# A change to a kernel

A Trainium2 kernel in raw Bass. Each change is traced through the code before it is run; then its result is given, and at the end why.

## The inputs

From the reference program:

~~~python
D_MODEL = 1024
BATCH = 1
SEQ = 512
DEPTH = 2
CHUNK = 64
N_A_LAYERS = DEPTH // 2
N_B_LAYERS = DEPTH - N_A_LAYERS
A_HEADS = 8
A_KEY_DIM = 128
A_VAL_DIM = D_MODEL // A_HEADS
A_FORGET_DIM = A_HEADS * A_KEY_DIM
A_IN_DIM = 2 * A_FORGET_DIM + 2 * D_MODEL
B_HEADS = 16
B_HEAD_DIM = D_MODEL // B_HEADS
B_DIM = B_HEADS * B_HEAD_DIM
B_PAST_CHUNKS = 8
B_BAND = (B_PAST_CHUNKS + 1) * CHUNK
REL_CLIP = 256
N_REL = REL_CLIP + CHUNK
FFN_DIM = -(-8 * D_MODEL // (3 * 256)) * 256
NORM_EPS = 1e-6
N_MOD = 6
MASK_VALUE = -1e30
MIN_FORGET = 1e-30
DEPTH_2 = 1
D_INNER = D_MODEL
M_WIDTH = D_INNER // 2
M_HEADS = 4
M_HEAD_DIM = M_WIDTH // M_HEADS
H_WIDTH = D_INNER - M_WIDTH
H_GROUPS = 8
HYENA_ORDER = 2
N_DIR = 2
CHUNK_2 = 128
FILTER_EMB = 33
FILTER_HIDDEN = 64
N_SIN = 3
DECAY_TARGET = 1e-2
FAST_DECAY_PCT = 0.3
SLOW_DECAY_PCT = 1.5
D_FF = 4 * D_MODEL
N_GATE = 2 * N_DIR * M_HEADS
EPS = 1e-6
OFF_MQ = 0
OFF_MK = OFF_MQ + M_WIDTH
OFF_HV = OFF_MK + M_WIDTH
def setup_inputs(seed=0):
    out = dict(first_inputs(seed))
    for name, value in second_inputs(seed + 1).items():
        if name != "x":
            out[name + "_2"] = value
    return out
def setup_inputs(seed=0):
    import zlib
    import numpy as np
    out = dict(_drawn_inputs(seed))
    spreads = {}
    factors = {'norm_mix': 6.774,
     'norm_ffn': 4.657,
     'a_out_norm': 7.838,
     'kv_norm': 8.0,
     'b_rel_bias': 2.927}
    for name, (base, spread) in spreads.items():
        noise = np.random.default_rng([zlib.crc32(name.encode()), seed]).standard_normal(out[name].shape)
        drawn = base * np.exp(spread * noise) if base else spread * noise
        out[name] = __import__('jax').numpy.asarray(drawn.astype(out[name].dtype))
    for name, factor in factors.items():
        out[name] = (out[name] * factor).astype(out[name].dtype)
    return out
~~~

## The kernel

This version passes the check below. Parts that the changes do not touch are left out, as marked.

~~~python
import itertools
import math
from contextlib import ExitStack
import concourse.bass as bass
from concourse import mybir
F32 = mybir.dt.float32
F32R = mybir.dt.float32r
I8 = mybir.dt.int8
ALU = mybir.AluOpType
ACT = mybir.ActivationFunctionType
AX = mybir.AxisListType
P = 128
# ... lines 13 to 16 left out
SLOT = 2048
# ... lines 18 to 49 left out
M_DIRECT = 8
M_HOOKED = 12
M_POOLED = M_DIRECT + M_HOOKED
# ... lines 53 to 55 left out
def plan_stream():
# ... lines 57 to 82 left out
    w("kk", 4, 1)
# ... lines 84 to 93 left out
    for g in range(MLP_G + 1):
        if g < MLP_G:
            one("mi", g)
        if g:
            one("mout", g - 1)
# ... lines 99 to 106 left out
def plan_heads():
    at = {}
    for h in range(A_HEADS):
# ... lines 110 to 113 left out
        for later, kind in ((2, "columns"), (3, "diagonal"), (4, "spread"), (6, "result")):
# ... lines 115 to 122 left out
W_AT, W_LIST, M_BEFORE = {}, [], []
for _s in STREAM:
    if _s[0] == "W":
        W_AT[_s[1:]] = len(W_LIST)
# ... lines 127 to 129 left out
RING_ITEMS = []
# ... lines 131 to 135 left out
W_STREAM = [s for s, item in enumerate(RING_ITEMS) if item[0] == "W"]
M_STREAM = [s for s, item in enumerate(RING_ITEMS) if item[0] == "M"]
NW = len(W_LIST)
NM = len(M_BEFORE)
NVMOD = NM // 4
(SH1_0, SC1_0, G1_0, SH2_0, SC2_0, G2_0, KSH, KSC, SH1_1, SC1_1, G1_1, SH2_1, SC2_1, G2_1) = range(14)
SCALES = {SC1_0: (0, "norm_mix0"), SC2_0: (1, "norm_ffn0"), KSC: (2, "kv_norm"), SC1_1: (3, "norm_mix1"), SC2_1: (4, "norm_ffn1")}
MODS_MIX0, MODS_GATE0, MODS_FFN0, MODS_OUT0, MODS_KV, MODS_ALL = range(6)
MOD_POINTS = [(M_DIRECT, 2), (14, 3), (M_POOLED, 5), (24, 6), (40, 10), (NM, NVMOD)]
M_NORM0 = range(14, M_POOLED)
M_NORMKV = range(40, 52)
assert MOD_POINTS[MODS_GATE0][0] == M_NORM0[0] and MOD_POINTS[MODS_KV][0] == M_NORMKV[0]
assert sum(b <= W_AT[("fo0", 0)] - 1 for b in M_BEFORE) == 24
assert sum(b <= W_AT[("kk", 0)] for b in M_BEFORE) == 52
M_INLINE = [m for m in range(NM) if m >= M_DIRECT and m not in M_NORM0 and m not in M_NORMKV]
FORWARD = [("a", 0), ("a", 1), ("b", 0), ("b", 1), ("a", 2), ("b", 2), ("a", 3), ("b", 3)]
RING, PREV = [], []
for _w, _item in enumerate(W_LIST):
    RING.append(0 if _w == 0 else RING[-1] if _item[0] == "dft" and _item[1] >= 2 else 1 - RING[-1])
    PREV.append(max((x for x in range(_w) if RING[x] == RING[_w]), default=None))
# ... lines 156 to 161 left out
def plan_outputs():
    first, ready, frees, used = {}, [], [], {}
    places, before, last = [], [], {}
    count = {"act": 0, "dve": 0}
    events = [0]
    def out(label, n, who, share=1, slots=(), banks=None):
        first.setdefault(label, len(ready))
        for i in range(n):
# ... lines 170 to 177 left out
            if slots and (i + 1) % (n // len(slots)) == 0:
                used[W_AT[slots[(i + 1) // (n // len(slots)) - 1]]] = events[0]
    def part(slot):
        events[0] += 1
        used[W_AT[slot]] = events[0]
# ... lines 183 to 208 left out
    out("kk", 8, "act", slots=[("kk", i) for i in range(4)])
# ... lines 210 to 218 left out
    out("mv", 4, "act", slots=[("mv", 1)])
    out("mo", 4, "dve", slots=[("mo", 0), ("mo", 1)], banks=(1,))
    out("h2", 12, "dve", slots=[("h2", i) for i in range(6)])
    for o in (0, 1):
        for table, f in FORWARD:
            out(f"f{table}{o}_{f}", 1, "act" if table == "a" else "dve", slots=[("dft", 2 * o + 1)] if (table, f) == ("b", 3) else ())
        if o:
            part(("dft", 0))
        out(f"iy{o}", 4, "dve", slots=[("dft", 2 * o + 2)], banks=(4, 5, 6, 7))
    out("wo2", 8, "dve", slots=[("wo2", i) for i in range(4)])
    for g in range(MLP_G + 1):
        if g < MLP_G:
            out(f"mi{g}", 2, "dve", 1, [("mi", g)])
        if g:
# ... lines 233 to 238 stand in the diff
    return ("dve", NLEV * h + i + 1) if i < NLEV else ("act", (GRAM_PER_HEAD - NLEV) * h + i - NLEV + 1)
PAIRS = B_HEADS // 2
NORM = {"mix0": 0, "ffn0": 9, "kv": 10, "ffn1": 11, "final": 12, "post2": 13, "mlp_post2": 14}
MAIN = {"mix0": 0, "ffn0": 1, "kv": 2, "ffn1": 3, "final": 4, "post2": 5, "mlp_pre2": 6, "mlp_post2": 7}
SUMMED = {name: 8 if name in ("mix0", "final", "mlp_pre2") else 6 for name in MAIN}
ADDS = {name: sum(SUMMED[x] for x in MAIN if MAIN[x] < MAIN[name]) for name in MAIN}
U_SPEC, U_MIX0, U_YA, U_FFN0, U_KV, U_MIX1, U_O, U_FFN1, U_PRE2 = 0, 8, 16, 24, 32, 40, 48, 52, 60
U_Y = [68, 76]
U_MIX2, U_MLP = 84, 88
G_SPEC, G_FFN0, G_O, G_FFN1 = 0, 8, 8 + FFN_CH, 12 + FFN_CH
G_Z = [12 + 2 * FFN_CH, 16 + 2 * FFN_CH]
G_M = 20 + 2 * FFN_CH
G_MLP = 24 + 2 * FFN_CH
NG = 4
MRING = 6
MLP_SUM = 5
FROM_NORM = {"mix0": 0, "ffn0": 8, "kv": 16, "mix1": 24, "ffn1": 32}
def build(nc, A, stop=None):
    hi_ring, raw_ring = 2, 3
    ctx = ExitStack()
    with ctx:
        def sb(name, shape, dt=F32):
            return ctx.enter_context(nc.sbuf_tensor(name, shape, dt))
        def sem(name):
            return ctx.enter_context(nc.semaphore(name))
        bank = [ctx.enter_context(nc.psum_tensor(f"bank{i}", [P, SEQ], F32)) for i in range(8)]
        raw = [sb(f"raw{i}", [P, SLOT]) for i in range(raw_ring)]
        w_hi = [sb(f"w_hi{i}", [P, SLOT], F32R) for i in range(hi_ring)]
        w_lo = [sb(f"w_lo{i}", [P, SLOT], F32R) for i in range(hi_ring)]
# ... lines 268 to 295 left out
        class Arena:
            def __init__(self, at=0):
                self.at = at
            def __call__(self, words):
                a = self.at
                self.at += words
                assert self.at <= pool_words, self.at
                return pool[:, a:a + words]
        def view(ap, *dims):
            letters = "abcd"[:len(dims)]
            return ap.rearrange(f"p ({' '.join(letters)}) -> p {' '.join(letters)}", **dict(zip(letters, dims)))
# ... lines 307 to 338 left out
        m_buf = [pool[:, a:a + SLOT] for a in (4096, 6144, 12288)]
        Facc = view(ar(KC * SEQ), KC, SEQ)
        m_kept = [pool[:, 8192 + 256 * x:8192 + 256 * (x + 1)] for x in range(len(M_NORMKV))]
# ... lines 342 to 370 left out
        gf = scr[:, 2:4, :]
        gt = scr[:, 4:6, :]
        gs = scr[:, 6:8, :]
        m_sum = scr[:, 4:6, :]
        m_sq = [scr[:, x, :] for x in (0, 1, 4, 5)]
        m_off = [[0, 512, 896, 1152], [0, 128, 384, 768]]
        ar = Arena(M_HEADS * SEQ)
        h_tok = [view(ar(TB * HW), TB, HW) for _ in range(3)]
        h_A = view(ar(TB * HW), TB, HW)
        h_kA = view(ar(2 * HW), 2, HW)
        h_kB = view(ar(2 * HW), 2, HW)
        h_r = ar(32)
        h_m = ar(32)
        h_t = scr[:, 0:6, :]
# ... lines 385 to 390 stand in the diff
        free = {"act": sem("out_free_act"), "dve": sem("out_free_dve")}
        gfree = {"act": sem("gram_free_act"), "dve": sem("gram_free_dve")}
        gram_ready = sem("gram_ready")
        vec_in, filt_in, x_in, mask_in, rel_in0, rel_in1, m_in = (
            sem(x) for x in ("vec_in", "filt_in", "x_in", "mask_in", "rel_in0", "rel_in1", "m_in"))
        rel_in = [rel_in0, rel_in1]
        rel_ready, mask_ready, taps_in = sem("rel_ready"), sem("mask_ready"), sem("taps_in")
        m_scaled = sem("m_scaled")
        mod_in = [sem(f"mod_in{x}") for x in range(3)]
        w4_in, row_done, row_out = sem("w4_in"), sem("row_done"), sem("row_out")
        const_ready = sem("const_ready")
        cact_ready, lb_d, lb_e, lb_ready = sem("cact_ready"), sem("lb_d"), sem("lb_e"), sem("lb_ready")
        h_upd, sq_done, sq_add = sem("h_upd"), sem("sq_done"), sem("sq_add")
        n_col, n_root, n_rec, n_bc = (sem(x) for x in ("n_col", "n_root", "n_rec", "n_bc"))
        u_t, u_h, u_l = sem("u_t"), sem("u_h"), sem("u_l")
        g_h, g_l = sem("g_h"), sem("g_l")
        vlink, plink = sem("vlink"), sem("plink")
        f_red, f_sin, tap_done, f_ws = sem("f_red"), sem("f_sin"), sem("tap_done"), sem("f_ws")
        f_dup, f_pairs, f_w4s = sem("f_dup"), sem("f_pairs"), sem("f_w4s")
        spec_ev = sem("spec_ev")
        spec_out = [sem(f"spec_out{x}") for x in range(4)]
        a_keys, a_qf, a_lvl, a_os, a_yd, a_gated = (sem(x) for x in ("a_keys", "a_qf", "a_lvl", "a_os", "a_yd", "a_gated"))
        sg_done = sem("sg_done")
        at_s, at_sc, at_mx, at_e, at_p, at_tr, at_pt, at_v = (
            sem(x) for x in ("at_s", "at_sc", "at_mx", "at_e", "at_p", "at_tr", "at_pt", "at_v"))
        cv_y, cv_q, tr_done, tr_ev = (sem(x) for x in ("cv_y", "cv_q", "tr_done", "tr_ev"))
        ml_sum = sem("ml_sum")
        mg_q, mg_e, mg_l, mg_rows, mg_tr, mg_cc, mg_em = (
            sem(x) for x in ("mg_q", "mg_e", "mg_l", "mg_rows", "mg_tr", "mg_cc", "mg_em"))
        ml_mb, ml_a, ml_w, ml_m, ml_s, ml_p, ml_num, ml_nev, ml_den, ml_rd, ml_bc, ml_h, ml_sq, ml_bf = (
            sem(x) for x in ("ml_mb", "ml_a", "ml_w", "ml_m", "ml_s", "ml_p", "ml_num", "ml_nev", "ml_den", "ml_rd",
                             "ml_bc", "ml_h", "ml_sq", "ml_bf"))
        ml_g = sem("ml_g")
        ml_col, ml_root, ml_rec, ml_nbc, ml_y = (sem(x) for x in ("ml_col", "ml_root", "ml_rec", "ml_nbc", "ml_y"))
        sp_in = [sem("sp_in0"), sem("sp_in1")]
        hy_y, hy_sq, hy_rs, hy_rt, hy_n, hy_tr, hy_yf = (
            sem(x) for x in ("hy_y", "hy_sq", "hy_rs", "hy_rt", "hy_n", "hy_tr", "hy_yf"))
        out_done = sem("out_done")
        p_col, p_mean, p_sq = (sem(x) for x in ("p_col", "p_mean", "p_sq"))
        fg_ready, p2_q, p2_rt, p2_rep, cv_d, og_done, mg_b = (
            sem(x) for x in ("fg_ready", "p2_q", "p2_rt", "p2_rep", "cv_d", "og_done", "mg_b"))
# ... lines 432 to 438 left out
        def partial(m):
            return m_kept[m - M_NORMKV[0]] if m in M_NORMKV else macc[:, m % MRING, :]
        def taken_before(m):
            return max((x for x in range(m) if x not in M_NORMKV and x % MRING == m % MRING), default=-1) + 1
        def summed(m):
            return (m_hooked, M_STEPPED.index(m) + 1) if m < M_POOLED else (m_pooled, m - M_POOLED + 1)
# ... lines 445 to 447 left out
        def used(label, i):
            return USED[W_AT[(label, i)]]
        def released(n):
# ... lines 451 to 456 left out
            return u_t, FROM_NORM["mix1" if name == "kv" else name] + 8
        def finished(name, c):
            first = {"ffn0": "wo0", "kv": f"fo0_{FFN_G - 1}", "ffn1": "wo1", "final": f"fo1_{FFN_G - 1}", "post2": "wo2",
                     "mlp_post2": f"mout{MLP_G - 1}"}
# ... lines 461 to 481 left out
        def _(sp):
# ... lines 483 to 493 left out
            for s, item in enumerate(RING_ITEMS):
                if s == 1:
                    sp.wait_ge(taps_in, 16 * 2)
                if s >= raw_ring:
                    kind, n = where[s - raw_ring]
                    if kind == "W":
                        sp.wait_ge(lo_done, n + 1)
# ... lines 501 to 512 left out
                sp.dma_start(raw[s % raw_ring][:, :], src).then_inc(raw_in[s % raw_ring], 16)
# ... lines 514 to 518 left out
        def _(pl):
# ... lines 520 to 527 left out
            def sum_mods():
# ... lines 529 to 532 left out
                for m in range(M_POOLED, NM):
# ... lines 534 to 538 left out
                    if m not in M_NORMKV:
# ... lines 540 to 554 left out
            pl.tensor_tensor(f_pair[:, FH:P], ident[:, 0:FH], ident[:, FH:P], ALU.subtract).then_inc(f_pairs, 1)
# ... lines 556 to 626 left out
        def _(pe):
# ... lines 628 to 633 left out
            def complete(mm, n=None, slot=None):
                mm.then_inc(product, 1)
                events[0] += 1
                assert n is None or READY[n] == events[0], (n, READY[n], events[0])
                assert slot is None or USED[slot] == events[0], (slot, USED[slot], events[0])
# ... lines 639 to 642 left out
            def weights(label, i):
                w = W_AT[(label, i)]
                pe.wait_ge(lo_done, w + 1)
                return w, w_hi[RING[w]], w_lo[RING[w]]
            def mods(w):
                for m in M_INLINE:
                    if M_BEFORE[m] == w:
                        for sums, vectors in MOD_POINTS:
                            if sums == m:
                                pe.wait_ge(mod_col, vectors)
                        mod_columns(m)
            def mod_columns(m):
                pe.wait_ge(*summed(m))
                for j in range(2):
                    mm = pe.matmul(bank[7][:, 2 * m + j:2 * m + j + 1],
                                   partial(m)[:, j * P:(j + 1) * P], onec[:, :], start=True, stop=True)
                mm.then_inc(mod_sum, 1)
            def row_mod(m):
                s = M_STREAM[m]
                src = raw[s % raw_ring]
                pe.wait_ge(cact_ready, 1)
                pe.wait_ge(raw_in[s % raw_ring], 16 * (s // raw_ring + 1))
# ... lines 665 to 715 left out
            def slot_tok(label, i, first, count, hook=None):
                w, hi, lo = weights(label, i)
                for kk in range(4):
                    k = 4 * (i % 2) + kk
                    wait_u(count + k + 1)
                    for j in range(4):
                        if k == 0:
                            claim(first + j)
                        mm = three(bank[PLACE[first + j]][:, :], u_hi[:, k, j * P:(j + 1) * P], u_lo[:, k, j * P:(j + 1) * P],
                                   hi[:, kk * 512:(kk + 1) * 512], lo[:, kk * 512:(kk + 1) * 512], k == 0, k == KC - 1)
                        if k == KC - 1:
                            complete(mm, first + j, w if j == 3 else None)
                        elif kk == 3 and j == 3:
                            complete(mm, slot=w)
                        if hook and j % 2:
                            hook(2 * kk + j // 2)
# ... lines 732 to 759 left out
            def mlp_slot(g):
                w, hi, lo = weights("mi", g)
                banks = [claim(FIRST[f"mi{g}"] + j) for j in range(2)]
                for k in range(KC):
                    wait_u(U_MLP + k + 1)
                    for j in range(2):
# ... lines 766 to 768 left out
                        if k == KC - 1:
                            complete(mm, FIRST[f"mi{g}"] + j, w if j else None)
# ... lines 771 to 780 left out
                square_cols(name, sq[0], False, False)
                pe.wait_ge(sq_done, 8 * MAIN[name] + 8)
                square_cols(name, sq[1], False, True).then_inc(n_col, 1)
            def norm_cols(n, src):
                for j in range(TB):
                    mm = pe.matmul(bank[6][:, j:j + 1], src[:, j * P:(j + 1) * P], onec[:, :], start=True, stop=True)
                mm.then_inc(n_col, 1)
            def spread(b, col):
                for j in range(TB):
                    mm = pe.matmul(b[:, j * P:(j + 1) * P], col[:, j:j + 1].broadcast_to((P, P)), ident[:, :], start=True, stop=True)
                return mm
            def norm_bc(n):
                pe.wait_ge(n_rec, n + 1)
                spread(bank[6], rc).then_inc(n_bc, 1)
# ... lines 795 to 811 stand in the diff
                for x in range(2):
                    n = 2 * i + x
                    b = claim(n)
                    c = x * SEQ // 2
                    if i == 0:
                        mm = pe.matmul(b[:, 0:SEQ // 2], f_w1[0:FE, :, :], f_z[0:FE, c:c + SEQ // 2], start=True, stop=True)
                    else:
                        pe.wait_ge(f_sin, n - 1)
                        mm = pe.matmul(b[:, 0:SEQ // 2], f_w2[0:FH, i - 1, :, :], f_h[0:FH, i - 1, c:c + SEQ // 2], start=True, stop=True)
                    complete(mm, n)
            pe.wait_ge(w4_in, 16 * 3)
            pe.wait_ge(f_pairs, 2)
            for o in (0, 1):
                pe.matmul(bank[4 + o][:, :], f_pair, f_w4[:, o * HW:(o + 1) * HW], start=True, stop=True).then_inc(f_w4s, 1)
            def taps(o, t):
                n = FIRST[f"taps{o}"] + 2 * t
                banks = [claim(n), claim(n + 1)]
                for x in range(2):
                    rows = slice(x * FH, (x + 1) * FH)
# ... lines 831 to 873 left out
            mod_columns(2)
            mod_columns(3)
            cos_part(1, u_high, lambda k: (u_l, 4 + k + 1), W_AT[("spec", 0)])
            mod_columns(4)
            mod_columns(5)
# ... lines 879 to 881 left out
            mod_columns(6)
            mod_columns(7)
            for j in range(2, 5):
                sin_block(1, j, g_all4, lambda k: (g_l, 4 + k + 1), W_AT[("spec", 1)] if j == 4 else None)
# ... lines 886 to 937 left out
            def do(events):
                for kind, h, step in events:
                    if kind == "pair":
                        pairs(h, step)
                    elif kind == "out":
                        head_out(h)
                    elif kind == "columns":
                        head_cols(h)
                    elif kind == "spread":
                        norm_bc(1 + h)
            for idx, (label, i) in enumerate(A_SLOTS):
                def hook(k, idx=idx):
                    do(events_at(idx, k))
                if label == "p0":
                    slot_std(label, i, FIRST[f"zf{i}"], U_MIX0, hook=hook)
                elif label == "g0":
                    slot_std(label, i, FIRST[f"g{i}"], U_MIX0, hook=hook)
                else:
# ... lines 956 to 965 stand in the diff
                    if g < FFN_G:
                        for i in (2 * g, 2 * g + 1):
                            if i:
                                slot_std(f"fi{layer}", i, FIRST[f"fi{layer}_{i}"], ucount)
                            else:
                                slot_behind_norm(f"fi{layer}", FIRST[f"fi{layer}_0"], ucount)
# ... lines 972 to 987 stand in the diff
            def query_steps(i):
                w, hi, lo = weights("qq", i)
                banks = [claim(FIRST["qq"] + 2 * i + j) for j in range(2)]
                for k in range(KC):
                    wait_u(U_MIX1 + k + 1)
                    for j in range(2):
                        c = k * 256 + j * P
                        mm = three(banks[j][:, :], hi[:, c:c + P], lo[:, c:c + P], u_hi[:, k, :], u_lo[:, k, :],
                                   k == 0, k == KC - 1)
                        if k == KC - 1:
                            complete(mm, FIRST["qq"] + 2 * i + j, w if j else None)
                    yield
            def out_steps(i):
                w, hi, lo = weights("wo1", i)
# ... lines 1002 to 1042 left out
            pe.wait_ge(mod_col, NVMOD)
            pe.wait_ge(*released(NORM["kv"]))
# ... lines 1045 to 1073 left out
            norm("ffn1", FIRST["fi1_0"])
# ... lines 1075 to 1185 left out
            assert next(gates, None) is None
# ... lines 1187 to 1212 left out
            for o in (0, 1):
# ... lines 1214 to 1249 left out
                if o:
                    complete(mm, slot=W_AT[("dft", 0)])
# ... lines 1252 to 1292 left out
            norm("post2", FIRST["mi0"])
# ... lines 1294 to 1301 left out
            for g in range(MLP_G + 1):
                if 2 <= g < MLP_G:
                    slot_std("mi", g, FIRST[f"mi{g}"], U_MLP)
# ... lines 1305 to 1310 left out
                if g:
                    slot_out("mout", g - 1, FIRST[f"mout{g - 1}"], G_MLP)
# ... lines 1313 to 1319 left out
            pe.wait_ge(*free_of(FIRST[f"mout{MLP_G - 1}"]))
            busy(bank[PLACE[FIRST[f"mout{MLP_G - 1}"]]], 2)
            norm_bc(NORM["mlp_post2"])
        @block.scalar
        def _(act):
            def scale_mod(m):
                i = m - M_POOLED
                act.wait_ge(mod_in[i % 3], 16 * (i // 3 + 1))
                for k in range(KC):
                    x = m_buf[i % 3][:, k * 256:(k + 1) * 256]
                    act.activation(x, x, ACT.Identity, bias=zcol[:, 0:1], scale=cact[:, k:k + 1]).then_inc(m_scaled, 1)
            fed = [0]
            def feed(upto):
                while fed[0] <= min(upto, NW - 1):
                    w = fed[0]
                    s = W_STREAM[w]
# ... lines 1336 to 1342 stand in the diff
                    fed[0] += 1
            def ahead(label, i):
                feed(W_AT[(label, i)] + hi_ring - 1)
            def read(n):
                act.wait_ge(product, READY[n])
                return bank[PLACE[n]]
            def evacuate(n, dst, func=ACT.Copy, **kw):
                act.activation(by_halves(dst), columns_by_half(read(n)), func, **kw).then_inc(free["act"], 1)
            def squares(name, src, chunks=range(KC)):
                for c in chunks:
                    act.wait_ge(*finished(name, c))
                    if c >= 2:
                        act.wait_ge(sq_add, ADDS[name] + c - 1)
                    elif name != "mix0":
                        act.wait_ge(*squares_taken(name, c))
                    act.activation(sq[c % 2], src[:, c, :], ACT.Square).then_inc(sq_done, 1)
            def root(n):
                act.wait_ge(n_col, n + 1)
                scale = 1.0 / P if 1 <= n <= A_HEADS else 1.0 / D
                wide = n in (NORM["ffn0"], NORM["kv"], NORM["ffn1"], NORM["post2"])
# ... lines 1363 to 1372 left out
            def modulated(name, count, scale, shift, reuse, between=None):
                act.wait_ge(mod_col, shift + 1)
# ... lines 1375 to 1388 left out
            def paired(o):
                act.wait_ge(f_w4s, o + 1)
                act.activation(f_w4[:, (2 + o) * HW:(3 + o) * HW], bank[4 + o][:, :], ACT.Copy).then_inc(f_ws, 1)
# ... lines 1392 to 1406 left out
            def upper_sum(o, t):
                act.wait_ge(*free_of(FIRST[f"taps{o}"] + 2 * t) if t else (tap_done, 2 * o + 1))
                dst = g_hi[:, t, :] if o == 0 else u_hi[:, 4 + t, :]
                act.activation(dst, tap_sum[t], ACT.Copy).then_inc(g_h if o == 0 else u_h, 1)
            def upper_dif(o, t):
                act.wait_ge(*free_of(FIRST[f"taps{o}"] + 2 * t + 1) if t else (tap_done, 2 * o + 2))
                dst = u_hi[:, t, :] if o == 0 else g_hi[:, t, :]
                act.activation(dst, tap_dif[t], ACT.Copy).then_inc(u_h if o == 0 else g_h, 1)
            half = 0
            def spectrum(o, f):
                nonlocal half
# ... lines 1418 to 1423 left out
                if f % TB:
                    act.activation(by_halves(st), columns_by_half(b), ACT.Copy, scale=2.0 / (2 * SEQ)).then_inc(free["act"], 1)
                else:
                    act.activation(by_halves(st), columns_by_half(b), ACT.Copy, scale=2.0 / (2 * SEQ)).then_inc(spec_ev, 1)
                    half += 1
                    act.wait_ge(spec_ev, half)
                    src, scale = (columns_by_half(b, 1), 1.0 / (2 * SEQ)) if f == 0 else (by_halves(spec_ny[0:1, :]), 1.0)
                    act.activation(by_halves(st[0:1, :]), src, ACT.Copy, scale=scale).then_inc(free["act"], 1)
                act.wait_ge(free["act"], FREES[n][1])
                act.dma_start(spec_dram[o, f // TB, f % TB], st).then_inc(spec_out[e % 4], 16)
            def nyquist(o):
                n = FIRST[f"sinp{o}"]
                act.activation(by_halves(spec_ny[0:1, :]), columns_by_half(read(n), 1), ACT.Copy, scale=1.0 / (2 * SEQ)).then_inc(free["act"], 1)
# ... lines 1437 to 1443 left out
            act.activation(m_row, bank[6][0:1, :], ACT.Copy).then_inc(row_out, 1)
# ... lines 1445 to 1465 left out
            def do(events):
                for kind, h, step in events:
                    if kind == "columns":
# ... lines 1469 to 1471 left out
                    if kind not in ("pair", "out") or step < NLEV:
                        continue
                    act.wait_ge(gram_ready, GRAM_PER_HEAD * h + step + 1)
                    b = bank[4 + (GRAM_PER_HEAD * h + step) % 2]
                    if step == NLEV:
                        act.wait_ge(gfree["dve"], NLEV * (h + 1))
                        blocks = b[:, :].rearrange("p (t s) -> p t s", t=TB)
                        act.activation(a_p[0:64, h % 2, :, 64:P], blocks[0:64, :, 64:P], ACT.Copy).then_inc(gfree["act"], 1)
                    elif step == NLEV + 1:
                        blocks = b[:, :].rearrange("p (t two s) -> p t two s", t=2, two=2)
                        act.activation(a_off[:, 0:256].rearrange("p (t s) -> p t s", t=2), blocks[:, :, 0, :], ACT.Copy).then_inc(gfree["act"], 1)
                    elif step == NLEV + 2:
                        act.activation(a_off[:, 256:768], b[:, :], ACT.Copy).then_inc(gfree["act"], 1)
                    else:
                        if h >= 2:
                            act.wait_ge(a_yd, h - 1)
                        act.activation(uf[h % 2], b[:, :], ACT.Copy).then_inc(a_os, 1)
                        act.wait_ge(n_col, h + 1 if h < 2 else h)
                        act.activation(sq[h % 2], b[:, :], ACT.Square).then_inc(gfree["act"], 1)
            def split_y(heads):
                for h in heads:
                    act.wait_ge(a_gated, h + 1)
                    act.wait_ge(product, used("g0", 3))
                    act.activation(u_hi[:, h, :], a_y[:, h, :], ACT.Copy).then_inc(u_h, 1)
# ... lines 1496 to 1520 left out
            for i in range(4):
                ahead("wo0", i)
                squares("ffn0", H, (2 * i, 2 * i + 1))
            def ffn(layer, ucount, gcount, sg):
                ahead_done = 0
                for g in range(FFN_G + 1):
                    if g < FFN_G:
                        for i in (2 * g, 2 * g + 1):
# ... lines 1529 to 1536 left out
                            act.activation(g_hi[:, (gcount + i) % NG, :], ff_h[:, i % 2, :], ACT.Copy).then_inc(g_h, 1)
                    if g:
                        ahead(f"fo{layer}", g - 1)
            root(NORM["ffn0"])
            modulated("ffn0", U_FFN0, SC2_0, SH2_0, lambda c: used("wo0", 3))
            ffn("0", U_FFN0, G_FFN0, 0)
            squares("kv", H)
            root(NORM["kv"])
            modulated("kv", U_KV, KSC, KSH, lambda c: used("fi0", FFN_CH - 1))
            for i in range(4):
                ahead("kk", i)
                for j in (0, 1):
                    evacuate(FIRST["kk"] + 2 * i + j, b_k[:, 2 * i + j, :])
# ... lines 1550 to 1566 left out
            def turned_weights(h, j):
# ... lines 1568 to 1570 left out
                act.activation(b_pt[:, h % 2, j % 2, 0:(j + 1) * P], bank[4 + h % 2][:, 0:(j + 1) * P],
                               ACT.Copy).then_inc(at_pt, 1)
            def upper_o(g):
                act.wait_ge(at_v, TB * (g + 1))
                if g < 4:
                    act.activation(g_hi[:, (G_O + g) % NG, :], bank[6 + g % 2][:, :], ACT.Copy).then_inc(g_h, 1)
                else:
                    act.wait_ge(product, used("qq", 3))
                    act.activation(u_hi[:, g, :], bank[6 + g % 2][:, :], ACT.Copy).then_inc(u_h, 1)
# ... lines 1580 to 1618 left out
            act.activation(R12, bank[7][:, :], ACT.Copy).then_inc(p2_rep, 1)
# ... lines 1620 to 1659 left out
            for h in range(M_HEADS):
                for d in range(2):
# ... lines 1662 to 1664 left out
                    act.activation(scr[:, 2 + d, :], bank[4 + d][:, :], ACT.Copy).then_inc(ml_nev, 1)
# ... lines 1666 to 1677 left out
            def turned(c):
                act.wait_ge(tr_done, c + 1)
                b = bank[4 + c % 2][:, :].rearrange("p (j f) -> p j f", j=TB)
                act.activation(h_tok[c // 4][:, :, (c % 4) * P:(c % 4 + 1) * P], b, ACT.Copy).then_inc(tr_ev, 1)
            for i in range(6):
# ... lines 1683 to 1694 left out
                if i == 3:
                    act.wait_ge(tr_ev, 4)
                    for k in range(4):
                        act.activation(g_hi[:, k, :], h_tok[0][:, k, :], ACT.Copy).then_inc(g_h, 1)
            for o in (0, 1):
                def upper_product(f):
                    act.wait_ge(hy_y, 4 * o + f + 1)
                    act.wait_ge(product, used("h2", 5) if o == 0 else used("dft", 2))
                    for x in (0, 1):
                        act.activation(u_hi[:, 4 * x + f, :], h_t[:, 2 + 2 * (f % 2) + x, :], ACT.Copy).then_inc(u_h, 1)
# ... lines 1705 to 1718 left out
                if o == 0:
                    act.wait_ge(product, used("dft", 1))
                    for j in range(TB):
                        act.wait_ge(*free_of(FIRST["iy0"] + j))
                        act.activation(g_hi[:, j, :], h_tok[1][:, j, :], ACT.Copy).then_inc(g_h, 1)
                    ahead("dft", 2)
            act.wait_ge(product, used("dft", 3))
            for h in range(M_HEADS):
                act.wait_ge(ml_y, h + 1)
                act.activation(g_hi[:, h, :], m_h[:, h, :], ACT.Copy).then_inc(g_h, 1)
            ahead("dft", 4)
            for j in range(TB):
                act.wait_ge(*free_of(FIRST["iy1"] + j))
                if j >= 2:
                    act.wait_ge(hy_rs, j - 1)
                act.activation(sq[j % 2], h_tok[2][:, j, :], ACT.Square).then_inc(hy_sq, 1)
            ahead("wo2", 0)
            act.wait_ge(hy_rs, TB)
            act.activation(h_r, h_m, ACT.Sqrt, bias=zcol[:, 1:2], scale=1.0 / 64).then_inc(hy_rt, 1)
            act.wait_ge(product, used("dft", 4))
            for c in range(4):
                act.wait_ge(hy_tr, c + 1)
                act.activation(u_hi[:, 4 + c, :], bank[4 + c % 2][:, :], ACT.Identity, bias=zcol[:, 0:1],
                               scale=vcol("hyena_norm", c)).then_inc(u_h, 1)
# ... lines 1743 to 1750 stand in the diff
                act.activation(u_hi[:, c, :], H[:, c, :], ACT.Identity, bias=zcol[:, 0:1],
                               scale=vcol("mlp_pre2", c)).then_inc(u_h, 1)
            for g in range(MLP_G + 1):
                if g < MLP_G:
                    ahead("mi", g)
                if g < 4:
                    squares("mlp_pre2", H, (2 * g, 2 * g + 1))
                if g < MLP_G:
                    for i in (2 * g, 2 * g + 1):
                        n = FIRST[f"mi{g}"] + i % 2
                        if i >= 2:
                            act.wait_ge(*free_of(FIRST[f"mi{g - 1}"] + i % 2))
                        act.activation(by_halves(ff_s[:, i % 2, :]), columns_by_half(read(n)), ACT.Relu).then_inc(sg_done, 1)
                if g:
                    ahead("mout", g - 1)
                if g < MLP_G:
                    for i in (2 * g, 2 * g + 1):
                        n = FIRST[f"mi{g}"] + i % 2
                        act.wait_ge(*free_of(n))
                        if g >= 2:
                            act.wait_ge(product, used("mout", g - 2))
                        act.activation(g_hi[:, (G_MLP + i) % NG, :], ff_h[:, i % 2, :], ACT.Copy).then_inc(g_h, 1)
# ... lines 1773 to 1776 left out
        def _(dve):
# ... lines 1778 to 1781 left out
                dve.wait_ge(vlink, links[0])
            fed = [0]
            def take_mods(point):
                sums, vectors = MOD_POINTS[point]
                dve.wait_ge(mod_sum, sums)
                for e in range(MOD_POINTS[point - 1][1] if point else 0, vectors):
                    b0 = VEC["mod_b0"][0] + e * KC
                    dve.tensor_tensor(modc[:, e * KC:(e + 1) * KC], bank[7][:, e * KC:(e + 1) * KC], vec[:, b0:b0 + KC],
                                      ALU.add).then_inc(mod_col, 1)
                    if e in SCALES:
                        idx, gain = SCALES[e]
                        dve.wait_ge(mod_col, e + 1)
                        dve.scalar_tensor_tensor(acol[:, idx * KC:(idx + 1) * KC], modc[:, e * KC:(e + 1) * KC], 1.0, vcols(gain),
                                                 ALU.add, ALU.mult).then_inc(acol_done, 1)
                dve.wait_ge(mod_col, vectors)
# ... lines 1797 to 1806 stand in the diff
                dve.wait_ge(product, READY[n])
                return bank[PLACE[n]]
            def lower_u(n, k, src):
                dve.wait_ge(u_h, n + 1)
                dve.tensor_tensor(u_lo[:, k, :], src, u_hi[:, k, :].bitcast(F32), ALU.subtract).then_inc(u_l, 1)
            def lower_g(n, src, at=None):
                at = n % NG if at is None else at
                dve.wait_ge(g_h, n + 1)
                dve.tensor_tensor(g_lo[:, at, :], src, g_hi[:, at, :].bitcast(F32), ALU.subtract).then_inc(g_l, 1)
            def add_square(name, c):
                k = MAIN[name]
                dve.wait_ge(sq_done, 8 * k + c + 1)
                if c == 0:
                    if name == "mlp_pre2":
                        dve.wait_ge(n_col, NORM["post2"] + 1)
# ... lines 1822 to 1841 left out
            def normalised(name, n, count, gain, shift=None):
                dve.wait_ge(n_bc, n + 1)
                if shift is not None:
                    dve.wait_ge(mod_col, shift + 1)
                def lower(c):
                    dve.wait_ge(u_h, count + c + 1)
                    hi = u_hi[:, c, :].bitcast(F32)
                    if shift is None:
                        ins = dve.tensor_tensor(u_lo[:, c, :], tn[c % 4], hi, ALU.subtract)
                    else:
                        ins = dve.scalar_tensor_tensor(u_lo[:, c, :], tn[c % 4], mcol(shift, c), hi, ALU.add, ALU.subtract)
# ... lines 1853 to 1871 left out
            def sum_mod(m, k):
                s = M_STREAM[m]
                src, acc = raw[s % raw_ring], macc[:, m % MRING, :]
                if k == 0:
                    dve.wait_ge(cact_ready, 1)
                    dve.wait_ge(raw_in[s % raw_ring], 16 * (s // raw_ring + 1))
# ... lines 1878 to 1880 left out
                else:
                    dve.wait_ge(m_step, (KC - 1) * M_STEPPED.index(m) + k)
# ... lines 1883 to 1891 left out
            dve.tensor_tensor(lbt[:, 0, :], vcols("a_lb"), vcols("a_lb"), ALU.subtract).then_inc(lb_d, 1)
# ... lines 1893 to 1895 left out
            link(dve.tensor_tensor(lbt[:, 4, :], lbt[:, 3, :], lbt[:, 3, :], ALU.subtract))
# ... lines 1897 to 1919 left out
            def lower_sum(o, t):
                x = TAP_ORDER.index(t) if o == 0 else TB + TAP_ORDER.index(t)
                (lower_g(x, tap_sum[t], t) if o == 0 else lower_u(x, 4 + t, tap_sum[t]))
            def lower_dif(o, t):
                x = TAP_ORDER.index(t)
# ... lines 1925 to 1963 left out
            def head_keys(h):
# ... lines 1965 to 1971 left out
                dve.tensor_scalar(k, zf, 1.0, noml, ALU.subtract, ALU.mult).then_inc(a_keys, 1)
# ... lines 1973 to 2035 left out
            take_mods(MODS_GATE0)
            for i in range(4):
# ... lines 2038 to 2040 left out
                pair_of_squares("ffn0", i)
# ... lines 2042 to 2068 left out
            factors(NORM["ffn0"])
            take_mods(MODS_FFN0)
            modulated("ffn0", NORM["ffn0"], U_FFN0, SC2_0, SH2_0)
            ffn("0", G_FFN0, 0, G2_0, "wo0", lambda c: add_square("kv", c) if c < SUMMED["kv"] else None)
            ahead("fo0", FFN_G - 1)
            factors(NORM["kv"])
            modulated("kv", NORM["kv"], U_KV, KSC, KSH)
            for label in ("kk", "vv"):
# ... lines 2077 to 2079 left out
            modulated("mix1", NORM["kv"], U_MIX1, SC1_1, SH1_1)
# ... lines 2081 to 2133 left out
            def lower_final(c):
# ... lines 2135 to 2137 left out
                dve.scalar_tensor_tensor(u_lo[:, c, :], H[:, c, :], fg[:, 0, c:c + 1], u_hi[:, c, :].bitcast(F32),
                                         ALU.mult, ALU.subtract).then_inc(u_l, 1)
# ... lines 2140 to 2192 left out
            for i in range(4):
# ... lines 2194 to 2213 left out
                if i == 2:
                    dve.wait_ge(mg_l, 1)
                    link(dve.scalar_tensor_tensor(r_f, r_f, 0.0, r_t, ALU.min, ALU.subtract))
# ... lines 2217 to 2219 left out
                if i == 3:
                    link(dve.tensor_tensor(r_s, r_i, r_t, ALU.subtract))
# ... lines 2222 to 2229 left out
            def exponents(h, d):
# ... lines 2231 to 2234 left out
                for i in range(TB):
# ... lines 2236 to 2238 left out
                    ins = dve.tensor_scalar(m_w[:, 2 * (h % 2) + d, o:o + z - a], bank[b][:, a:z], m_cc[:, x:x + 1], 0.0,
                                            ALU.subtract, ALU.max)
# ... lines 2241 to 2304 left out
            for o in (0, 1):
# ... lines 2306 to 2308 left out
                for f in range(4):
# ... lines 2310 to 2326 left out
                    dve.tensor_tensor(yc, aa, bb, ALU.subtract)
# ... lines 2328 to 2361 left out
            for c in range(4):
                dve.wait_ge(u_h, U_MIX2 + c + 1)
                dve.scalar_tensor_tensor(u_lo[:, 4 + c, :], bank[4 + c % 2][:, :], vcol("hyena_norm", c), u_hi[:, 4 + c, :].bitcast(F32),
                                         ALU.mult, ALU.subtract).then_inc(u_l, 1)
# ... lines 2366 to 2368 left out
                    dve.tensor_copy(by_halves(Facc[:, c, :]), columns_by_half(read(FIRST["wo2"] + c))).then_inc(free["dve"], 1)
                pair_of_squares("post2", i)
            def add_normalised(name, gain, before, after=None):
                dve.wait_ge(n_bc, NORM[name] + 1)
                for c in range(KC):
                    ins = dve.scalar_tensor_tensor(tn[c % 2], Facc[:, c, :], vcol(gain, c), bank[6][:, :], ALU.mult, ALU.mult)
                    if after and c:
                        after(c - 1)
                    link(ins)
                    dve.tensor_tensor(H[:, c, :], H[:, c, :], tn[c % 2], ALU.add).then_inc(h_upd, 1)
                if after:
                    after(KC - 1)
                dve.wait_ge(h_upd, before + KC)
            def lower_mlp(c):
# ... lines 2383 to 2390 stand in the diff
            for g in range(MLP_G + 1):
                if g < MLP_G:
                    ahead("mi", g)
                    for i in (2 * g, 2 * g + 1):
                        dve.wait_ge(sg_done, 2 * FFN_CH + i + 1)
                        if i >= 2:
                            dve.wait_ge(g_l, G_MLP + i - 1)
# ... lines 2398 to 2405 stand in the diff
                    dve.tensor_scalar(m2[:, 0:TB], bank[6][:, 0:TB], 1.0 / D, EPS, ALU.mult, ALU.add).then_inc(p_mean, 1)
                    dve.wait_ge(p_mean, 1)
                    dve.scalar_tensor_tensor(m2[:, TB:2 * TB], m2[:, 0:TB], D * EPS, m2[:, 0:TB], ALU.mult, ALU.mult).then_inc(p_sq, 1)
                if g == 0:
                    lower_hidden(0)
                    lower_hidden(1)
                if g:
                    for c in range(KC):
                        if c == 2:
                            ahead("mout", g - 1)
                        if c in (4, 5) and g < MLP_G:
                            lower_hidden(2 * g + c - 4)
                        b = read(FIRST[f"mout{g - 1}"] + c)
                        if g == 1:
                            dve.tensor_copy(by_halves(Facc[:, c, :]), columns_by_half(b)).then_inc(free["dve"], 1)
                        else:
                            dve.wait_ge(*free_of(FIRST[f"mout{g - 2}"] + c))
                            dve.tensor_tensor(by_halves(Facc[:, c, :]), by_halves(Facc[:, c, :]), columns_by_half(b), ALU.add).then_inc(free["dve"], 1)
                        if g == MLP_G and 0 < c <= SUMMED["mlp_post2"]:
                            add_square("mlp_post2", c - 1)
            factors(NORM["mlp_post2"])
            add_normalised("mlp_post2", "mlp_post2", 16)
def table_of(label, i):
# ... lines 2429 to 2434 left out
for _item in W_LIST:
# ... lines 2436 to 2438 left out
    W_SOURCE.append(PACKED.index(_key))
M_SOURCE = len(PACKED)
def pack(inputs):
# ... lines 2442 to 2444 left out
    def columns(v):
        return np.asarray(v).reshape(-1, P).T
    table = np.zeros((P, NVEC), np.float32)
    def put(name, value):
        a, z = VEC[name]
        assert value.shape[1] == z - a, name
        table[:value.shape[0], a:z] = value
    put("c", columns(f["c"]))
    put("mod_b0", columns(f["mod_b"][0]))
    put("kv_mod_b", columns(f["kv_mod_b"]))
    put("mod_b1", columns(f["mod_b"][1]))
    for i in (0, 1):
        put(f"norm_mix{i}", columns(f["norm_mix"][i]))
        put(f"norm_ffn{i}", columns(f["norm_ffn"][i]))
    for name, key in (("kv_norm", "kv_norm"), ("final_norm", "final_norm"), ("pre2", "norm_mix_pre_2"),
# ... lines 2460 to 2462 left out
        put(name, columns(f[key]))
# ... lines 2464 to 2482 left out
    kv = f["kv_w"]
# ... lines 2484 to 2487 left out
    def tok(w, i):
        n, half = divmod(i, 2)
        return by_rows(w[half * 512:(half + 1) * 512, n * 512:(n + 1) * 512], 4)
    def rows(w, g):
        return by_rows(w[256 * g:256 * (g + 1)], 2)
    def slot(label, i):
# ... lines 2494 to 2502 left out
        if label == "vv":
            return tok(kv[:, D:], i)
# ... lines 2505 to 2510 left out
        if label == "mout":
            return rows(f["w_mlp_out_2"], i)
        src = {"wo0": f["a_w_out"][0], "kk": kv[:, :D], "qq": f["b_w_q"][0], "wo1": f["b_w_o"][0], "mqk": w2, "mo": w2[:, 3072:],
               "h2": w2[:, 1024:], "wo2": f["w_out_2"], "mi": f["w_mlp_in_2"]}[label]
        return std(src, i)
    wts = np.empty((M_SOURCE + NM, P, SLOT), np.float32)
    for n, key in enumerate(PACKED):
        wts[n] = (by_rows(tables[key], TB) if isinstance(key, str) else slot(*key)).reshape(P, SLOT)
    mods = [f["mod_w"][0], f["kv_mod_w"], f["mod_w"][1]]
    n = M_SOURCE
    for w in mods:
        for i in range(w.shape[1] // 256):
            wts[n] = std(w, i).reshape(P, SLOT)
# ... lines 2524 to 2564 left out
~~~

## The check

Each version is built for the chip and then run in the instruction-level simulator with its race detector on. The run must end, and the outputs must be finite and agree with the reference within bounds. A version can fail by a data race, a semaphore race, a deadlock, NaN or inf, wrong values, a read of memory that it has not written, or a refusal by the build. The simulator fills memory that was never written with NaN and refuses most reads of bytes that still belong to an earlier tile.

## Change 1, to the kernel above

~~~diff
--- before.py
+++ after.py
@@ -233,6 +233,8 @@
             out(f"mout{g - 1}", 8, "dve", 1, [("mout", g - 1)])
     return first, ready, frees, used, places, before
 FIRST, READY, FREES, USED, PLACE, BEFORE = plan_outputs()
+HALVED = [W_AT[("mi", 1)], W_AT[("mout", 0)]]
+HALVES = [slice(0, SLOT // 2), slice(SLOT // 2, SLOT)]
 GRAM_PER_HEAD = 11
 def gram_free(j):
     h, i = divmod(j, GRAM_PER_HEAD)
@@ -385,6 +387,7 @@
         spec_dram = nc.dram_tensor("spectra", (2, 2, TB, P, HW), F32).ap()
         raw_in = [sem(f"raw_in{i}") for i in range(raw_ring)]
         hi_done, lo_done = sem("hi_done"), sem("lo_done")
+        hi_half, lo_half = sem("hi_half"), sem("lo_half")
         m_hooked, m_pooled, m_step = sem("m_hooked"), sem("m_pooled"), sem("m_step")
         mod_sum, mod_col, acol_done = sem("mod_sum"), sem("mod_col"), sem("acol_done")
         product = sem("product")
@@ -795,17 +798,25 @@
             def busy(b, count):
                 for _ in range(count):
                     pe.matmul(b[:, 0:P], ident[:, :], ones[:, :], start=True, stop=True)
-            def norm(name, target):
+            def norm(name, target, columns=()):
                 n = NORM[name]
                 b = claim(target)
                 pe.wait_ge(sq_add, ADDS[name] + SUMMED[name])
                 pe.wait_ge(*released(n - 1))
                 square_cols(name, ssum, True, False)
-                busy(b, 5)
+                for m in columns[0:2]:
+                    mod_columns(m)
+                busy(b, 2 if columns else 5)
                 last_cols(name)
-                busy(b, 2)
+                for m in columns[2:3]:
+                    mod_columns(m)
+                if not columns:
+                    busy(b, 2)
                 norm_bc(n)
-                busy(b, 6)
+                for m in columns[3:6]:
+                    mod_columns(m)
+                if not columns:
+                    busy(b, 6)
             pe.wait_ge(filt_in, 16 * 5)
             pe.wait_ge(const_ready, 4)
             for i in range(3):
@@ -956,10 +967,6 @@
                     slot_tok(label, i, FIRST[f"v{i // 2}"], U_MIX0, hook=hook)
             do(A_LATE)
             for i in range(4):
-                if i == 3:
-                    pe.wait_ge(mod_col, MOD_POINTS[MODS_GATE0][1])
-                    for m in M_NORM0:
-                        mod_columns(m)
                 slot_std("wo0", i, FIRST["wo0"] + 2 * i, U_YA)
             def ffn(layer, ucount, gcount):
                 for g in range(FFN_G + 1):
@@ -972,16 +979,16 @@
                     if g:
                         slot_out(f"fo{layer}", g - 1, FIRST[f"fo{layer}_{g - 1}"], gcount)
             pe.wait_ge(mod_col, MOD_POINTS[MODS_GATE0][1])
-            norm("ffn0", FIRST["fi0_0"])
+            norm("ffn0", FIRST["fi0_0"], M_NORM0)
             ffn("0", U_FFN0, G_FFN0)
             pe.wait_ge(mod_col, MOD_POINTS[MODS_KV][1])
-            norm("kv", FIRST["kk"])
+            norm("kv", FIRST["kk"], M_NORMKV[0:6])
             for i in range(4):
                 if i:
                     slot_std("kk", i, FIRST["kk"] + 2 * i, U_KV)
                 else:
                     slot_behind_norm("kk", FIRST["kk"], U_KV)
-                    for m in M_NORMKV:
+                    for m in M_NORMKV[6:]:
                         mod_columns(m)
             for i in range(4):
                 slot_tok("vv", i, FIRST[f"vv{i // 2}"], U_KV)
@@ -1336,7 +1343,11 @@
                     act.wait_ge(raw_in[s % raw_ring], 16 * (s // raw_ring + 1))
                     if PREV[w] is not None:
                         act.wait_ge(product, USED[PREV[w]])
-                    act.activation(w_hi[RING[w]][:, :], raw[s % raw_ring][:, :], ACT.Copy).then_inc(hi_done, 1)
+                    if w in HALVED:
+                        for half, done in zip(HALVES, (hi_half, hi_done)):
+                            act.activation(w_hi[RING[w]][:, half], raw[s % raw_ring][:, half], ACT.Copy).then_inc(done, 1)
+                    else:
+                        act.activation(w_hi[RING[w]][:, :], raw[s % raw_ring][:, :], ACT.Copy).then_inc(hi_done, 1)
                     for m in range(M_POOLED, NM):
                         if M_BEFORE[m] == w:
                             scale_mod(m)
@@ -1743,8 +1754,8 @@
             for i in range(4):
                 ahead("wo2", i)
                 squares("post2", Facc, (2 * i, 2 * i + 1))
+            ahead("mi", 0)
             root(NORM["post2"])
-            ahead("mi", 0)
             for c in range(KC):
                 act.wait_ge(h_upd, 8 + c + 1)
                 act.wait_ge(product, used("wo2", 3))
@@ -1797,10 +1808,26 @@
             def feed(upto):
                 while fed[0] <= min(upto, NW - 1):
                     w = fed[0]
+                    if w in HALVED:
+                        first_half(w)
+                        second_half(w)
+                        continue
                     dve.wait_ge(hi_done, w + 1)
                     dve.tensor_tensor(w_lo[RING[w]][:, :], raw[W_STREAM[w] % raw_ring][:, :], w_hi[RING[w]][:, :].bitcast(F32),
                                       ALU.subtract).then_inc(lo_done, 1)
                     fed[0] += 1
+            def lower_half(w, half):
+                return dve.tensor_tensor(w_lo[RING[w]][:, half], raw[W_STREAM[w] % raw_ring][:, half],
+                                         w_hi[RING[w]][:, half].bitcast(F32), ALU.subtract)
+            def first_half(w):
+                assert w == fed[0]
+                dve.wait_ge(hi_half, HALVED.index(w) + 1)
+                lower_half(w, HALVES[0]).then_inc(lo_half, 1)
+            def second_half(w):
+                dve.wait_ge(hi_done, w + 1)
+                dve.wait_ge(lo_half, HALVED.index(w) + 1)
+                lower_half(w, HALVES[1]).then_inc(lo_done, 1)
+                fed[0] += 1
             def ahead(label, i):
                 feed(W_AT[(label, i)] + hi_ring - 1)
             def read(n):
@@ -2383,8 +2410,9 @@
                 dve.wait_ge(u_h, U_MLP + c + 1)
                 dve.scalar_tensor_tensor(u_lo[:, c, :], H[:, c, :], vcol("mlp_pre2", c), u_hi[:, c, :].bitcast(F32),
                                          ALU.mult, ALU.subtract).then_inc(u_l, 1)
+            first_half(W_AT[("mi", 1)])
             factors(NORM["post2"])
-            ahead("mi", 0)
+            second_half(W_AT[("mi", 1)])
             add_normalised("post2", "post2", 8, lower_mlp)
             def lower_hidden(i):
                 lower_g(G_MLP + i, ff_h[:, i % 2, :])
@@ -2398,8 +2426,8 @@
                         n = FIRST[f"mi{g}"] + i % 2
                         dve.tensor_tensor(by_halves(ff_h[:, i % 2, :]), by_halves(ff_s[:, i % 2, :]), columns_by_half(read(n)),
                                           ALU.mult).then_inc(free["dve"], 1)
-                if g < 4:
-                    for c in (2 * g, 2 * g + 1):
+                if 0 < g < 4:
+                    for c in range(2 * g if g > 1 else 0, 2 * g + 2):
                         add_square("mlp_pre2", c)
                 if g == MLP_SUM:
                     dve.wait_ge(p_col, 1)
~~~

### Trace

1. The diff, hunk by hunk.
- `HALVED` (`mi` 1, `mout` 0) and `HALVES` (columns 0..1023 and 1024..2047) are added.
- Two semaphores, `hi_half` and `lo_half`, are added.
- `norm` takes `columns`. It issues `mod_columns` (bank 7, `mod_sum`) in place of some `busy` matmuls.
- `M_NORM0` (14..19) leaves `wo0` slot 3 and goes into `norm("ffn0")`.
- 40..45 go into `norm("kv")`; 46..51 stay behind `kk` 0.
- ACT `feed` copies a halved slot in two pieces.
- ACT `ahead("mi", 0)` moves before `root(NORM["post2"])`.
- DVE `feed` gains `first_half` and `second_half`.
- DVE splits `mi` 1 around `factors(NORM["post2"])`.
- DVE `add_square("mlp_pre2", c)` is skipped at g = 0; g = 1 does c = 0..3, g = 2 does 4, 5 and g = 3 does 6, 7.

2. Names and operands. `lower_half` and its companions are closures, defined before any call that reaches a halved slot. `half` in ACT's `feed` is local to `feed`, so the `half` counter used by `spectrum` is untouched. The operands are column slices of the same SBUF tensors, legal on ACT and DVE. Two more semaphores stay within the 256 on the core, of which some are reserved.

3. Do the halves leave a reader unordered? ACT waits for `product >= USED[PREV[w]]`, then writes half 0 with `hi_half` +1 and half 1 with `hi_done` +1. DVE half 0 waits for `hi_half >= 1` (`mi` 1) or 2 (`mout` 0). DVE half 1 waits for `hi_done >= w + 1` and for `lo_half >= 1` or 2, then raises `lo_done`. PE waits for `lo_done >= w + 1`, which implies both low halves and both high halves. The SP reload of `raw` waits for `lo_done`, so all four reads of `raw` are behind it. Each counter has one incrementing engine. Closed.

4. Does `assert w == fed[0]` hold at `first_half(W_AT[("mi", 1)])`? The stream runs `wo2` 3, `mi` 0, `mi` 1, `mout` 0. A DVE `ahead("wo2", 3)` feeds up to W + 1, which is `mi` 0, so `fed[0]` would be `mi` 1. DVE's own call sits in left-out lines. The old `ahead("mi", 0)` at this place fed through `mi` 1, which agrees with that. No fault is visible.

5. Can ACT block at the moved `ahead("mi", 0)`? Its `PREV` is `wo2` 3, and PE finishes that slot without the post2 root. Its raw load needs only the low part of an older slot. ACT then raises `hi_half`, and DVE can pass `first_half` before `factors`. Closed.

6. `M_NORM0` in `norm`. The slices [0:2], [2:3] and [3:6] give 14, 15, then 16, then 17..19: all six, in order. Bank 7 was last read by `take_mods(MODS_GATE0)`, and PE's wait for `mod_col >= 3` still stands before `norm("ffn0")`. DVE's `take_mods(MODS_FFN0)` needs `mod_sum` 20 after `factors`; PE's last three columns follow `norm_bc`, whose wait on `n_rec` is met inside `factors`. No cycle there. The next inline m = 20 waits for `mod_col >= 5` through `mods`.

7. Could the later `mod_sum` starve the pooled sums? m = 20 needs slot 2 of `macc`, so `mod_sum >= 15`. With three `m_buf` buffers, ACT's scaling of m = 20..22 does not need a finished pooled sum; 23 would. The asserts put 20..23 before `fo0` 0, so 23 most likely belongs to an `fi0` slot, but its exact place and Pool's program are left out. No failure can be drawn from printed lines.

8. The kv part. PE waits for `mod_col >= 10` before `norm("kv")`, after DVE's reads of bank 7. `summed(40)` is `m_pooled >= 21`. By ACT's `ahead` for the last `fo0` slot, `kk` 0 is fed and the scalings up to m = 51 are issued, before it reaches `squares("kv")`. 46..51 follow in order. Closed.

9. The squares of `mlp_pre2`: is each square still added before its buffer is needed? ACT's `squares` has `if c >= 2: act.wait_ge(sq_add, ADDS[name] + c - 1)`, because `sq` has two buffers. Calls in the MLP loop: g = 0 gives c = 0, 1; g = 1 gives c = 2, 3; g = 2 gives 4, 5; g = 3 gives 6, 7. Each stands before that g's Relu with `sg_done` +1.

10. DVE's order in one g is: `ahead("mi", g)`; for both i, `dve.wait_ge(sg_done, 2 * FFN_CH + i + 1)` and the multiply into `ff_h`; then the `add_square` block.

11. Run g = 0. ACT squares c = 0 and 1, then issues Relu for i = 0 and 1, bringing `sg_done` to 2·FFN_CH + 2. DVE multiplies i = 0 and 1. The new test `0 < g < 4` is false, so `sq_add` stays at `ADDS["mlp_pre2"]`. ACT goes on to `g_hi`, DVE to `lower_hidden(0)` and `lower_hidden(1)`.

12. Run g = 1. ACT feeds, then enters `squares` with c = 2 and waits for `sq_add >= ADDS + 1`. Only DVE's `add_square("mlp_pre2", 0)` can supply that: `ADDS` is the exact sum of the additions of earlier names (`SUMMED` 6 or 8 each), and `mlp_post2` is added only at g = MLP_G. DVE at g = 1 first waits for `sg_done >= 2·FFN_CH + 3`, which is ACT's Relu for i = 2. That Relu stands after the blocked `squares` on ACT, whose queue the Trainium skill (PSUM page) describes as strict FIFO.

13. Does another path break this? `sg_done` received FFN_CH from each of the two FFN layers and 2 at g = 0, so the third is missing. `lower_mlp` is printed and adds no squares. The only printed `add_square("mlp_pre2", ...)` call is the altered block, behind that wait. In the old order g = 0 added c = 0 and 1, meeting ADDS + 1 and ADDS + 2 beforehand. Now ACT waits for DVE and DVE waits for ACT, on every schedule. PE and SP soon stop behind them.

14. Weighing. The halved slots and moved column sums hold up in the printed lines, with some placement left out. The cycle at MLP g = 1 between `sq_add` and `sg_done` is certain, and nothing earlier is shown to fail. The forecast is a hang.

Verdict before the run: it deadlocks (chance of passing: 3 in 100).

### Result

The version deadlocked.

~~~text
DeadlockException: Deadlock detected!
simulate(): machine quiescent with 6 timeline(s) still parked — deadlock:
  Core 0: ACT waits for DVE, DVE waits for ACT.
  Core 0: ACT is stuck at I-15644 (Activation, kernel.py:1369): sq_add (Sem143) is 40 and must be >= 41. DVE I-19573 (TensorCopy, kernel.py:1853) would add 1, but comes 5 instructions after I-19565, where DVE is stuck; 13 more instructions would add to it.
  Core 0: DVE is stuck at I-19565 (EventSemaphore, just before kernel.py:2427): sg_done (Sem173) is 46 and must be >= 47. ACT I-15650 (Activation, kernel.py:1774) would add 1, but comes 4 instructions after I-15644, where ACT is stuck; 29 more instructions would add to it.
  Core 0: SP is stuck at I-368 (DMACopy, kernel.py:516): lo_done (Sem104) is 131 and must be >= 132. DVE I-19588 (TensorTensor, kernel.py:1816) would add 1, but comes 14 instructions after I-19565, where DVE is stuck; 28 more instructions would add to it.
  Core 0: PL is stuck at I-20266 (EventSemaphore, just after kernel.py:628): barrier_Pool_Activation_PE_DVE_SP_gather (Sem96) is 0 and must be >= 4. ACT I-20257 (Drain, just after kernel.py:1786) would add 1, but comes 205 instructions after I-15644, where ACT is stuck; 3 more instructions would add to it.
  Core 0: PE is stuck at I-11298 (EventSemaphore, just before kernel.py:634): out_free_dve (Sem115) is 303 and must be >= 304. DVE I-19566 (TensorTensor, kernel.py:2427) would add 1, but comes 1 instruction after I-19565, where DVE is stuck; 157 more instructions would add to it.
~~~

## Trying a fix

Step 12 found it: ACT stops with sq_add at 40 of 41, DVE with sg_done at 46 of 47. The test `0 < g < 4` set it off. A repair can add squares 0 and 1 before that wait; after `lower_hidden(1)` keeps the hidden chunks first.

~~~diff
--- before.py
+++ after.py
@@ -2428,5 +2428,5 @@
                                           ALU.mult).then_inc(free["dve"], 1)
                 if 0 < g < 4:
-                    for c in range(2 * g if g > 1 else 0, 2 * g + 2):
+                    for c in (2 * g, 2 * g + 1):
                         add_square("mlp_pre2", c)
                 if g == MLP_SUM:
@@ -2438,4 +2438,6 @@
                     lower_hidden(0)
                     lower_hidden(1)
+                    add_square("mlp_pre2", 0)
+                    add_square("mlp_pre2", 1)
                 if g:
                     for c in range(KC):
~~~

At g = 0 ACT supplies both squares and both `g_h` counts without any later addition, so DVE reaches `add_square` 0 and 1. ACT's waits at g = 1 are then met before its Relu. Order and total of the additions stay the same. The body of `add_square` is partly left out, and a race after the former stop could still show; both risks look small. Chance of passing: 92 in 100.

The patched version passed the check.

The run confirms that the cycle is gone and that the halved slots and moved column sums pass beside the patch; no run tested those hunks alone, and the patched version was not run on a chip. The patch cures the fault. It gives up carrying the additions of squares 0 and 1 into g = 1, but keeps them behind `lower_hidden`. The top of trip g = 1, before the `sg_done` wait, is another place that would break the cycle.

## Why change 1 failed

What decides is that a wait can be met only by work that does not itself stand behind that wait. This follows from the code's waits, together with the PSUM page of the Trainium skill: the ScalarE and VectorE queues are strict FIFO. Before the change, `if g < 4:` with `for c in (2 * g, 2 * g + 1):` kept DVE's additions one trip ahead of ACT's need. A chip would hang too (not run).

The trace in hindsight. The forecast was right, by the true cause. Steps 9 to 13 decided it, step 12 above all, and the message confirms both waits.

Step 4 rested on a left-out DVE `ahead("wo2", ...)` call, and step 7 on the unprinted place of m = 23 and on Pool's program. The run reached the MLP loop, so `assert w == fed[0]` held and the moved column sums did not hang. The patched version keeps the halved slots and the moved `mod_columns`, so the check accepts both.

To carry over. When additions that release the buffers of a ring move to a later trip, find the producer's wait on them and check whether the consumer, in that later trip, first waits for something the producer issues after that wait.
